# A change to a kernel

A Trainium2 kernel in raw Bass. Each change is traced through the code before it is run; then its result is given, and at the end why.

## The inputs

From the reference program:

~~~python
D_MODEL = 1024
BATCH = 1
SEQ = 2048
DEPTH = 2
DEC_BATCH = 8
DEC_SEQ = 1
PAST_LEN = 16384
PAGE_SIZE = 128
N_EVEN = (DEPTH + 1) // 2
N_ODD = DEPTH // 2
RMS_EPS = 1e-6
NORM_EPS = 1e-5
RET_HEADS = 4
RET_DK = D_MODEL // RET_HEADS // 2
RET_DV = D_MODEL // RET_HEADS
RET_QK_WIDTH = RET_HEADS * RET_DK
RET_V_WIDTH = RET_HEADS * RET_DV
RET_CHUNK = 128
ROPE_BASE = 10000.0
S5_GROUP = 16
S5_WIDTH = D_MODEL
S5_GROUPS = S5_WIDTH // S5_GROUP
S5_STATE = 64
S5_DT_MIN = 1e-3
S5_DT_MAX = 1e-1
HG_HEAD_DIM = 128
HG_WIDTH = D_MODEL
HG_HEADS = HG_WIDTH // HG_HEAD_DIM
HG_CHUNK = 64
MIX0_WIDTH = RET_V_WIDTH + S5_WIDTH
IN0_WIDTH = 2 * RET_QK_WIDTH + 2 * RET_V_WIDTH + 2 * S5_WIDTH
SPLIT0 = (RET_QK_WIDTH, 2 * RET_QK_WIDTH, 2 * RET_QK_WIDTH + RET_V_WIDTH,
          2 * RET_QK_WIDTH + 2 * RET_V_WIDTH, 2 * RET_QK_WIDTH + 2 * RET_V_WIDTH + S5_WIDTH)
IN1_WIDTH = 4 * HG_WIDTH
kernel_name = "retnet_s5_hgrn2_hybrid_step"
~~~

The reference program's inputs, by name, type and shape:

~~~text
x_prompt: float32 [1, 2048, 1024]
x_sample: float32 [8, 1, 1024]
state_ret: float32 [1, 8, 4, 128, 256]
state_s5_re: float32 [1, 8, 64, 64]
state_s5_im: float32 [1, 8, 64, 64]
state_hgrn: float32 [1, 8, 8, 128, 128]
norm_w: float32 [2, 1024]
final_norm_w: float32 [1024]
w_in0: float32 [1, 1024, 5120]
ret_gn_w: float32 [1, 1024]
s5_lam_re: float32 [1, 64, 64]
s5_lam_im: float32 [1, 64, 64]
s5_log_dt: float32 [1, 64]
s5_b_re: float32 [1, 64, 64, 16]
s5_b_im: float32 [1, 64, 64, 16]
s5_c_re: float32 [1, 64, 16, 64]
s5_c_im: float32 [1, 64, 16, 64]
s5_d: float32 [1, 1024]
s5_glu_w: float32 [1, 1024, 1024]
s5_glu_b: float32 [1, 1024]
w_out0: float32 [1, 2048, 1024]
w_in1: float32 [1, 1024, 4096]
hg_lower_bounds: float32 [2, 1024]
hg_norm_w: float32 [1, 1024]
w_out1: float32 [1, 1024, 1024]
~~~

## The kernel

This version passes the check below. Parts that the changes do not touch are left out, as marked.

~~~python
from contextlib import ExitStack, contextmanager
import concourse.bass as bass
from concourse import mybir
F32 = mybir.dt.float32
F32R = mybir.dt.float32r
ACT = mybir.ActivationFunctionType
ALU = mybir.AluOpType
P = 128
D = 1024
KD = D // P
T = 2048
NT = T // P
NS = 8
TT = T + NS
BLK = 512
BLOCKS = [(b, c0, min(TT, (TT // 8 * (b + 1) + 4) // 5 * 8) - c0)
          for b, c0 in enumerate((TT // 8 * b + 4) // 5 * 8 for b in range(5))]
NB = len(BLOCKS)
RH, HH = 4, 8
CREDIT = 16
# ... lines 21 to 30 left out
YCH = UCH - NS - 1
XC = CHH + 1
COLS = (HALF + NS, HALF)
HBLOCKS = (((0, 344), (344, 344), (688, 344)), ((0, 512), (512, 512)))
N_U, N_P0 = KD, 40
# ... lines 36 to 43 left out
def pipelined(eng, front, back, count=NT):
    front(0, 0, 0)
    with eng.Fori(0, count // 2 - 1) as i:
        front(i * 2 + 1, i, 1)
        back(i * 2, i, 0)
        front(i * 2 + 2, i + 1, 0)
        back(i * 2 + 1, i, 1)
    front(count - 1, count // 2 - 1, 1)
    back(count - 2, count // 2 - 1, 0)
def tile_steps(eng, step):
    step((0, 0, 0), None)
    step((1, 0, 1), (0, 0, 0))
    with eng.Fori(0, NT // 2 - 1) as i:
# ... lines 57 to 62 left out
    def sem(name):
        made.append(nc.alloc_semaphore(name=f"{tag}_{name}"))
        return made[-1]
# ... lines 66 to 68 left out
def project(nc, tag, prelude, src, weights, n_strips, dst, consts, glu=None):
    with ExitStack() as ctx:
        def sb(name, shape, dt=F32):
            return ctx.enter_context(nc.sbuf_tensor(f"{tag}_{name}", shape, dt))
        sem = ctx.enter_context(semaphores(nc, tag))
        norm = prelude == "norm"
        h_hi = sb("h_hi", [P, KD, TT], F32R)
        h_lo = sb("h_lo", [P, KD, TT], F32R)
        w_raw = [sb(f"w_raw{i}", [P, KD, P]) for i in range(2)]
        w_hi = [sb(f"w_hi{i}", [P, KD, P], F32R) for i in range(2)]
        w_lo = [sb(f"w_lo{i}", [P, KD, P], F32R) for i in range(2)]
        if norm:
            xt = [sb(f"xt{i}", [P, D]) for i in range(2)]
            xn = [sb(f"xn{i}", [P, D]) for i in range(2)]
            ident = sb("ident", [P, P])
            wrow = sb("wrow", [P, D])
            stat = [sb(f"stat{i}", [P, 3]) for i in range(2)]
            eps = sb("eps", [P, 1])
        out_flat = [sb(f"out{i}", [P, 2 * L8 * YCH])[:] for i in range(2)]
        if glu:
            bias = sb("bias", [P, KD])
            gate = [sb(f"gate{i}", [P, 2 * L8 * YCH]) for i in range(2)]
            sig = [sb(f"sig{i}", [P, BLK]) for i in range(2)]
        psum = ctx.enter_context(nc.psum_tensor(f"{tag}_psum", [P, 8, BLK], F32))
        const_ld = sem("const_ld")
        x_ld = [sem(f"x_ld{i}") for i in range(4)]
        w_ld = [sem(f"w_ld{i}") for i in range(2)]
        g_ld = [sem(f"g_ld{i}") for i in range(2)]
        stored = [sem(f"stored{i}") for i in range(2)]
        sq_done, rms_done, rstd_done, eps_set = sem("sq_done"), sem("rms_done"), sem("rstd_done"), sem("eps_set")
        xn_done, tp_done, hi_done, lo_done = sem("xn_done"), sem("tp_done"), sem("hi_done"), sem("lo_done")
        w_hi_done, w_lo_done = sem("w_hi_done"), sem("w_lo_done")
        blk_done, ev_done = sem("blk_done"), sem("ev_done")
        gate_done, y_done, yg_done = sem("gate_done"), sem("y_done"), sem("yg_done")
# ... lines 103 to 108 stand in the diff
            return out_flat[k % 2] if k % 4 < 2 else gate[k % 2][:]
        def y_views(k):
            stage = staged(k).rearrange("p (h t c) -> p h t c", h=2, c=YCH)
            return [((hf * HALF, (hf + 1) * HALF, L8), stage[:, hf, :, 0:CHH].rearrange("p t c -> p c t"))
                    for hf in range(2)] + \
                [((T, TT, 1), stage[:, 0, 0:1, CHH + 1:YCH].rearrange("p t c -> p c t"))]
        block = ctx.enter_context(nc.Block())
        @block.sync
        def _(sp):
            for par in range(2):
                sp.dma_start(w_raw[par][:], weights[par]).then_inc(w_ld[par], 16)
            if norm:
                sp.dma_start(wrow[:], src["w"].unsqueeze(0).broadcast_to([P, D])).then_inc(const_ld, 16)
                sp.dma_start(ident[:], consts["ident"]).then_inc(const_ld, 16)
            if glu:
                sp.dma_start(bias[:], glu["bias"]).then_inc(const_ld, 16)
            def load_x(t, use, par, n):
                sp.wait_ge(xn_done, t + 1)
                sp.dma_start(xt[par][0:n, :], x_tile(t, n)).then_inc(x_ld[par], 16)
            if norm:
                with sp.Fori(0, NT // 2) as i:
# ... lines 130 to 132 left out
            else:
                for k in range(KD):
                    if k >= 4:
                        sp.wait_ge(lo_done, k - 3)
                    sp.dma_start(staged(k).rearrange("p (h n) -> p h n", h=2), src["y"][k]).then_inc(x_ld[k % 4], 16)
            def raw_strip(i, par):
                sp.wait_ge(w_lo_done, i * 2 + (par + 3))
                sp.dma_start(w_raw[par][:], weights[i * 2 + (par + 2)]).then_inc(w_ld[par], 16)
            def gate_strip(i, par):
                if glu:
                    sp.wait_ge(yg_done, (i * 2 + par) * NB + NB)
                    sp.dma_start(gate[par][:, 0:T].rearrange("p (t c) -> p t c", c=P),
                                 glu["z"][:, :, bass.ds(i * 2 + (par + glu["gate0"]), 1), :]
                                 .rearrange("t p s c -> p t (s c)")).then_inc(g_ld[par], 16)
                    sp.dma_start(gate[par][:, T:TT],
                                 glu["zs"][:, bass.ds(i * 2 + (par + glu["gate0"]), 1), :]
                                 .rearrange("p s c -> p (s c)")).then_inc(g_ld[par], 16)
            if glu:
                sp.wait_ge(lo_done, KD)
            with sp.Fori(0, n_strips // 2 - 1) as i:
# ... lines 153 to 155 left out
            for par in range(2):
                gate_strip(n_strips // 2 - 1, par)
        @block.gpsimd
        def _(pool):
            pool.sem_inc(w_lo_done, 2)
            with pool.Fori(0, n_strips // 2) as i:
                for par in range(2):
                    pool.wait_ge(w_ld[par], i * 16 + 16)
                    pool.wait_ge(blk_done, i * (2 * NB) + (par + 1) * NB)
                    pool.sem_inc(waited, 1)
                    pool.tensor_copy(w_hi[par][:], w_raw[par][:]).then_inc(w_hi_done, 1)
                    pool.wait_ge(w_hi_done, i * 2 + (par + 1))
                    pool.tensor_tensor(w_lo[par][:], w_raw[par][:], w_hi[par][:].bitcast(F32),
                                       ALU.subtract).then_inc(w_lo_done, 1)
        @block.scalar
        def _(act):
            for par in range(2):
                act.sem_inc(stored[par], CREDIT)
            if not glu:
                act.sem_inc(ev_done, NB)
            def square(t, i, par, n=P):
                act.wait_ge(x_ld[par], i * 16 + 16)
                act.wait_ge(tp_done, t + 1)
                act.activation(xn[par][0:n, :], xt[par][0:n, :], ACT.Square, scale=D ** -0.5,
# ... lines 180 to 183 left out
            def high(t, i, par, n=P):
                act.wait_ge(tp_done, t + 3)
                cols = slice(T, TT) if n < P else bass.ds(i * (2 * P) + par * P, P)
                act.activation(h_hi[:, :, cols], tp_view(par, n), ACT.Copy).then_inc(hi_done, 1)
            if norm:
                act.wait_ge(eps_set, 1)
                pipelined(act, square, high)
                square(NT, NT // 2, 0, NS)
                high(NT - 1, NT // 2 - 1, 1)
                high(NT, NT // 2, 0, NS)
            else:
                for k in range(KD):
                    act.wait_ge(x_ld[k % 4], 16 * (k // 4 + 1))
                    for d, s in y_views(k):
                        ins = act.activation(h_hi[:, k, :][:, d[0]:d[1]].rearrange("p (c t) -> p c t", t=d[2]),
                                             s, ACT.Copy)
                        ins.then_inc(hi_done, 1)
            def strip(i, s, par, stores):
# ... lines 202 to 208 stand in the diff
                eng.dma_start(dst["z"][:, :, bass.ds(s, 1), :].rearrange("t p s c -> p t (s c)"),
                              out_flat[par][:, 0:T].rearrange("p (t c) -> p t c", c=P))\
                    .then_inc(stored[par], 16)
                eng.dma_start(dst["zs"][:, bass.ds(s, 1), :].rearrange("p s c -> p (s c)"),
                              out_flat[par][:, T:TT]).then_inc(stored[par], 16)
            if glu:
                act.wait_ge(const_ld, 16)
                with act.Fori(0, n_strips // 2) as i:
                    for par in range(2):
                        s = i * 2 + par
                        act.wait_ge(g_ld[par], i * 32 + 32)
                        act.activation(gate[par][:, 0:TT], gate[par][:, 0:TT], ACT.Silu).then_inc(gate_done, 1)
                        for b, c0, n in BLOCKS:
# ... lines 222 to 228 stand in the diff
                for par in range(2):
                    act.wait_ge(stored[par], 32 * (n_strips // 2) + CREDIT)
            else:
                with act.Fori(0, n_strips // 2) as i:
                    for par in range(2):
                        strip(i, i * 2 + par, par, i * 32 + CREDIT)
                for par in range(2):
                    act.wait_ge(stored[par], 32 * (n_strips // 2) + CREDIT)
        @block.vector
        def _(dve):
            def normalise(t, i, par, n=P):
                dve.wait_ge(rms_done, t + 1)
                dve.reciprocal(stat[par][0:n, 2:3], stat[par][0:n, 1:2]).then_inc(rstd_done, 1)
# ... lines 242 to 245 left out
            def low(t, i, par, n=P):
                dve.wait_ge(hi_done, t + 1)
                cols = slice(T, TT) if n < P else bass.ds(i * (2 * P) + par * P, P)
                dve.tensor_tensor(h_lo[:, :, cols], tp_view(par, n), h_hi[:, :, cols].bitcast(F32),
                                  ALU.subtract).then_inc(lo_done, 1)
            if norm:
                dve.memset(eps[:], RMS_EPS).then_inc(eps_set, 1)
                dve.sem_inc(xn_done, 2)
                dve.sem_inc(lo_done, 2)
                dve.wait_ge(const_ld, 32)
                pipelined(dve, normalise, low)
# ... lines 257 to 259 left out
            else:
                for k in range(KD):
                    dve.wait_ge(hi_done, 3 * (k + 1))
                    for d, s in y_views(k):
                        cols = slice(d[0], d[1])
                        ins = dve.tensor_tensor(
                            h_lo[:, k, :][:, cols].rearrange("p (c t) -> p c t", t=d[2]), s,
                            h_hi[:, k, :][:, cols].bitcast(F32).rearrange("p (c t) -> p c t", t=d[2]),
                            ALU.subtract)
                    ins.then_inc(lo_done, 1)
            if glu:
                dve.sem_inc(yg_done, 2 * NB)
                dve.wait_ge(lo_done, KD)
                with dve.Fori(0, n_strips // 2) as i:
                    for par in range(2):
                        s = i * 2 + par
                        dve.wait_ge(stored[par], i * 32 + CREDIT)
                        dve.wait_ge(gate_done, s + 1)
                        for b, c0, n in BLOCKS:
                            o = out_flat[par][:, c0:c0 + n]
                            dve.tensor_tensor(
                                o, h_hi[:, bass.ds(s, 1), c0:c0 + n].rearrange("p s c -> p (s c)").bitcast(F32),
                                h_lo[:, bass.ds(s, 1), c0:c0 + n].rearrange("p s c -> p (s c)").bitcast(F32),
                                ALU.add).then_inc(y_done, 1)
                            dve.wait_ge(y_done, s * (2 * NB) + (2 * b + 1))
                            dve.tensor_tensor(o, o, gate[par][:, c0:c0 + n], ALU.mult).then_inc(y_done, 1)
                            dve.wait_ge(y_done, s * (2 * NB) + (2 * b + 2))
                            dve.wait_ge(ev_done, s * NB + (b + 1))
                            dve.tensor_tensor(o, o, sig[b % 2][:, 0:n], ALU.mult).then_inc(yg_done, 1)
        @block.tensor
        def _(pe):
            pe.sem_inc(blk_done, 2 * NB)
            def norm_tile(t, par, n):
                pe.wait_ge(xn_done, t + 3)
                pe.wait_ge(lo_done, t + 1)
                for k in range(KD):
# ... lines 296 to 323 stand in the diff
def rounds(eng, n, body):
    if n == 1:
        body(0)
    else:
        with eng.Fori(0, n) as i:
            body(i)
def project_s5(nc, a, x_in, z, y_dram, out_p, out_s):
    PI = 3.141592653589793
    LP = L8 + 1
    N_S5 = 10
    IN = NS + 1 + CHH
    STEPS = 17
    EV, BLKS = 4, 6
    with ExitStack() as ctx:
        def sb(name, shape, dt=F32):
            return ctx.enter_context(nc.sbuf_tensor(f"p0_{name}", shape, dt))
        sem = ctx.enter_context(semaphores(nc, "p0"))
        def scratch(name, shape):
            return nc.dram_tensor(name, shape, F32, kind="Internal").ap()
        u_dram = scratch("u_s5", [2, KD, P // GC, L8, GC, UCH])
        kpad, kmat = scratch("kpad", [NG, GC, 2 * P]), scratch("kmat", [NG, P, P])
        wt_dram, g_dram = scratch("wt_s5", [NPAIR, P, 2, P]), scratch("g_s5", [NPAIR, P, 2, P])
        h_hi, h_lo = sb("h_hi", [P, KD, COLS[0]], F32R), sb("h_lo", [P, KD, COLS[0]], F32R)
        w_raw = [sb(f"w_raw{i}", [P, KD, P]) for i in range(2)]
        w_hi = [sb(f"w_hi{i}", [P, KD, P], F32R) for i in range(2)]
        w_lo = [sb(f"w_lo{i}", [P, KD, P], F32R) for i in range(2)]
        xt = [sb(f"xt{i}", [P, D]) for i in range(2)]
        xn = [sb(f"xn{i}", [P, D]) for i in range(2)]
        ident, wrow = sb("ident", [P, P]), sb("wrow", [P, D])
# ... lines 353 to 355 left out
        out_flat = [o[:].rearrange("p l c -> p (l c)") for o in out_buf]
# ... lines 357 to 401 left out
        ps = ctx.enter_context(nc.psum_tensor("p0_psum", [P, 8, BLK], F32))
        const_ld, s5_ld = sem("const_ld"), sem("s5_ld")
        x_ld, w_ld = [sem(f"x_ld{i}") for i in range(2)], [sem(f"w_ld{i}") for i in range(2)]
        stored = [sem(f"stored{i}") for i in range(2)]
        (sq_done, rms_done, rstd_done, eps_set, xn_done, tp_done, hi_done, lo_done, w_hi_done, w_lo_done, blk_done,
         ev_done, zeroed, waited) = (sem(n) for n in (
             "sq_done", "rms_done", "rstd_done", "eps_set", "xn_done", "tp_done", "hi_done", "lo_done", "w_hi_done",
             "w_lo_done", "blk_done", "ev_done", "zeroed", "waited"))
# ... lines 410 to 428 left out
        def stores_before(hf, s):
            return CREDIT + sum(store_units(h, k) for h in range(2) for k in range(s % 2, N_P0, 2) if (h, k) < (hf, s))
        block = ctx.enter_context(nc.Block())
        @block.sync
        def _(sp):
            for par in range(2):
                sp.dma_start(w_raw[par][:], a["w_in0"][par]).then_inc(w_ld[par], 16)
            sp.dma_start(wrow[:], a["norm_w"][0].unsqueeze(0).broadcast_to([P, D])).then_inc(const_ld, 16)
            sp.dma_start(ident[:], a["ident"]).then_inc(const_ld, 16)
            def load_x(hf, t, tile, n):
# ... lines 439 to 441 left out
                sp.dma_start(xt[no % 2][0:n, :], x_in["x"][tile, :, :] if n == P else x_in["s"])\
                    .then_inc(x_ld[no % 2], 16)
# ... lines 444 to 457 left out
            def load_unit(half, n, i, par):
                def at(n, per):
                    return slice(n * per, (n + 1) * per) if isinstance(n, int) else bass.ds(n * per, per)
# ... lines 461 to 466 left out
                sp.dma_start(u[par], u_dram[half, i, 2 * UP * par:2 * UP * (par + 1)].rearrange("g r ch c -> (r ch) g c"))\
                    .then_inc(slot_ld[par], 16)
            def strips(hf, s0, n, job):
                def two(i):
                    for par in range(2):
                        s = i * 2 + (s0 + par)
                        sp.wait_ge(w_lo_done, i * 2 + (hf * N_P0 + s0 + par + 1))
# ... lines 474 to 477 left out
                        if s0 < N_U:
                            sp.wait_ge(ev_done, i * (6 - 2 * hf) + (blocks_before(hf, s0 + par + 1) - BLKS + EV))
                            for k in range(P // GC):
                                sp.dma_start(u_dram[hf, s, k].rearrange("r ch c -> ch r c"),
                                             out_buf[par][k * GC:(k + 1) * GC, :, :]).then_inc(stored[par], 16)
# ... lines 483 to 499 left out
                with sp.Fori(0, NU // 2 - 1) as i:
                    two(i)
                two(NU // 2 - 1)
            def kmats():
                sp.wait_ge(zero_st, 16)
                for e in range(2):
                    sp.wait_ge(k_st[e], 16 * (NPAIR // 2) + CREDIT)
                    sp.wait_ge(g_st[e], 16 * (NPAIR // 2) + CREDIT)
                    sp.wait_ge(wt_st[e], 16 * (NPAIR // 2) + CREDIT)
# ... lines 509 to 511 left out
            for s0, n, job in STRETCHES[0]:
                if job == "unit":
                    kmats()
                    for par in range(2):
                        sp.wait_ge(stored[par], stores_before(0, N_U + par))
# ... lines 517 to 523 left out
            for s0, n, job in STRETCHES[1]:
                if job == "unit":
                    for par in range(2):
                        sp.wait_ge(stored[par], stores_before(1, N_U + par))
# ... lines 528 to 531 left out
            for par in range(2):
                sp.wait_ge(y_st[par], 64 * NU + CREDIT)
        @block.gpsimd
        def _(pool):
            for hf in range(2):
                with pool.Fori(0, N_P0 // 2) as i:
                    for par in range(2):
                        pool.wait_ge(w_ld[par], i * 16 + (16 * (N_P0 // 2) * hf + 16))
                        pool.wait_ge(blk_done, i * (6 - 2 * hf) + (blocks_before(hf, par) - (3, 2)[hf]))
                        pool.sem_inc(waited, 1)
                        pool.tensor_copy(w_hi[par][:], w_raw[par][:]).then_inc(w_hi_done, 1)
                        pool.wait_ge(w_hi_done, i * 2 + (N_P0 * hf + par + 1))
                        pool.tensor_tensor(w_lo[par][:], w_raw[par][:], w_hi[par][:].bitcast(F32),
                                           ALU.subtract).then_inc(w_lo_done, 1)
        @block.scalar
        def _(act):
            for par in range(2):
                act.sem_inc(stored[par], CREDIT)
                act.sem_inc(wt_st[par], CREDIT)
                act.sem_inc(y_st[par], CREDIT)
            act.sem_inc(ev_done, EV)
            act.sem_inc(wt_done, 2)
            act.sem_inc(y_done, 1)
            def square(hf, t, tile, n):
                no, par = no_of(hf, t), no_of(hf, t) % 2
                act.wait_ge(x_ld[par], 16 * (no // 2 + 1))
                if no >= 2:
                    act.wait_ge(tp_done, no - 1)
                act.activation(xn[par][0:n, :], xt[par][0:n, :], ACT.Square, scale=D ** -0.5,
# ... lines 561 to 564 left out
            def high(hf, t, tile, n):
                no, par = no_of(hf, t), no_of(hf, t) % 2
                act.wait_ge(tp_done, no + 1)
                if hf:
                    act.wait_ge(blk_done, blocks_before(0, N_P0 - 1) + (t * P + n - 1) // 344 + 1)
                act.activation(h_hi[:, :, t * P:t * P + n], tp_view(par, n), ACT.Copy).then_inc(hi_done, 1)
            def prelude(hf):
                tiles = tiles_of(hf)
                square(hf, *tiles[0])
# ... lines 574 to 577 left out
            def evict(hf, s0, i, par):
                act.wait_ge(stored[par], i * store_units(hf, s0) + stores_before(hf, s0 + par))
                for b, (c0, n) in enumerate(HBLOCKS[hf]):
                    act.wait_ge(blk_done, i * (6 - 2 * hf) + (blocks_before(hf, s0 + par) + b + 1))
                    bank = ps[:, b if hf == 0 else 2 * par + b, :]
                    if s0 >= N_U:
                        act.activation(out_flat[par][:, c0:c0 + n], bank[:, 0:n], ACT.Copy).then_inc(ev_done, 1)
# ... lines 585 to 592 left out
                    ins.then_inc(ev_done, 1)
                if s0 < N_U:
                    return
                act.wait_ge(ev_done, i * (6 - 2 * hf) + (blocks_before(hf, s0 + par + 1) - BLKS + EV))
                k = bass.ds(i * 2 + (s0 + par - N_U), 1) if not isinstance(i, int) else \
                    slice(i * 2 + s0 + par - N_U, i * 2 + s0 + par - N_U + 1)
                act.dma_start(z["z"][hf * NTH:(hf + 1) * NTH, :, k, :].rearrange("t p s c -> p t (s c)"),
                              out_flat[par][:, 0:HALF].rearrange("p (t c) -> p t c", c=P)).then_inc(stored[par], 16)
                if hf == 0:
                    act.dma_start(z["zs"][:, k, :].rearrange("p s c -> p (s c)"), out_flat[par][:, HALF:COLS[0]])\
                        .then_inc(stored[par], 16)
            def strips(hf, s0, n, job):
                def two(i):
                    for par in range(2):
                        evict(hf, s0, i, par)
                        if job == "setup":
                            for e in range(2):
                                at = 2 * (s0 - SETUP_0) + 2 * par + e
                                act.wait_ge(wt_mm, i * 4 + (at + 1))
                                act.wait_ge(wt_st[e], i * 32 + (16 * (at // 2) + CREDIT))
# ... lines 613 to 616 left out
                        if job == "unit":
                            act.wait_ge(y_mm, i * 2 + (NU * hf + par + 3))
                            act.wait_ge(y_st[par], i * 64 + (64 * (NU // 2) * hf + CREDIT))
# ... lines 620 to 648 left out
            for par in range(2):
                act.wait_ge(stored[par], stores_before(1, N_P0 - 2 + par) + 16)
        @block.vector
        def _(dve):
# ... lines 653 to 660 left out
            def low(hf, t, tile, n):
                no, par = no_of(hf, t), no_of(hf, t) % 2
                dve.wait_ge(hi_done, no + 1)
                cols = slice(t * P, t * P + n)
                dve.tensor_tensor(h_lo[:, :, cols], tp_view(par, n), h_hi[:, :, cols].bitcast(F32),
                                  ALU.subtract).then_inc(lo_done, 1)
            def prelude(hf):
                tiles = tiles_of(hf)
# ... lines 669 to 674 left out
            for par in range(2):
                dve.memset(out_flat[par], 0.0)
                dve.memset(w_apart[par][:], 0.0)
                dve.sem_inc(k_st[par], CREDIT)
                dve.sem_inc(g_st[par], CREDIT)
            dve.memset(zeros[:], 0.0).then_inc(zeroed, 1)
            dve.sem_inc(k_done, 2)
# ... lines 682 to 755 left out
            def further(k, jl, jn):
                shape = [P, jn, k]
                ta, tb, tc, td = (o[:, 0:jn * k].rearrange("p (j k) -> p j k", k=k) for o in (xt[0], xt[1], xn[0], xn[1]))
                js, near, far = slice(jl, jl + jn), slice(1, k + 1), slice(k + 1, 2 * k + 1)
# ... lines 760 to 768 left out
            while k < CHH:
                for part in range(max(1, k * NPAIR // D)):
                    jn = min(NPAIR, D // k)
# ... lines 772 to 782 left out
            def power_products(j, base, first, tmp, c):
                return dve.tensor_tensor(
                    tmp[c],
                    bcast(base[:, :, bass.ds(j, 1), :].rearrange("p c j h -> p c (j h)"), 2, L8),
                    bcast(bcast(power[:, bass.ds(j, 1), c, first:first + L8].rearrange("p j k -> p (j k)"), 1, 2), 3,
# ... lines 788 to 796 left out
            def tables(j, i, par):
# ... lines 798 to 803 left out
                for q in range(2):
                    rows = slice(q * NP, (q + 1) * NP)
# ... lines 806 to 810 left out
                dve.wait_ge(g_st[par], i * 16 + CREDIT)
                dve.wait_ge(prod_done, j * 3 + 3)
                for q in range(2):
                    rows = slice(q * NP, (q + 1) * NP)
# ... lines 815 to 817 left out
            def take_k(j, i, par):
                dve.wait_ge(k_mm, j + 3)
                dve.wait_ge(k_st[par], i * 16 + CREDIT)
# ... lines 821 to 824 left out
            pipelined(dve, tables, take_k, NPAIR)
            take_k(NPAIR - 1, NPAIR // 2 - 1, 1)
            def unit(half, i, par):
                base, pairs = i * (2 * STEPS) + (NU * half + par) * STEPS + 1, bass.ds(i * (2 * UP) + UP * par, UP)
                at = i * 2 + (NU * half + par)
# ... lines 830 to 842 left out
                if half == 0:
# ... lines 844 to 861 left out
                for q in range(2):
                    rows = slice(q * NP, (q + 1) * NP)
# ... lines 864 to 871 left out
            def units(half):
                with dve.Fori(0, NU // 2) as i:
                    for par in range(2):
                        unit(half, i, par)
            for e in range(2):
                dve.wait_ge(wt_st[e], 16 * (NPAIR // 2) + CREDIT)
                dve.wait_ge(g_st[e], 16 * (NPAIR // 2) + CREDIT)
            dve.wait_ge(k_done, NPAIR + 2)
            link(dve.memset(h_in[:, :, :, 0], 0.0))
            dve.sem_inc(step_done, 1)
            dve.sem_inc(hs_done, 1)
# ... lines 883 to 886 left out
        def _(pe):
            pe.sem_inc(blk_done, BLKS)
            pe.sem_inc(y_mm, 2)
            pe.sem_inc(k_mm, 2)
            pe.wait_ge(const_ld, 32)
            def prelude(hf):
                if hf:
                    pe.wait_ge(y_done, NU + 1)
                for t, _, n in tiles_of(hf):
                    no, par = no_of(hf, t), no_of(hf, t) % 2
                    pe.wait_ge(xn_done, no + 1)
                    if no >= 2:
                        pe.wait_ge(lo_done, no - 1)
                    for k in range(KD):
                        ins = pe.transpose(tp_view(par, n)[:, k, :], xn[par][0:n, k * P:(k + 1) * P], ident[0:n, 0:n])
                    ins.then_inc(tp_done, 1)
            def strip(hf, s0, i, par):
                pe.wait_ge(w_lo_done, i * 2 + (N_P0 * hf + s0 + par + 1))
                for b, (c0, n) in enumerate(HBLOCKS[hf]):
                    if s0 == 0 and par == 0:
                        pe.wait_ge(lo_done, min(no_of(hf, (c0 + n + P - 1) // P), no_of(hf, len(tiles_of(hf)))))
                    pe.wait_ge(ev_done, i * (6 - 2 * hf) + (blocks_before(hf, s0 + par) + b - BLKS + EV - 2))
                    bank = ps[:, b if hf == 0 else 2 * par + b, 0:n]
                    for k in range(KD):
                        for j, (wv, h) in enumerate(((w_hi, h_hi), (w_hi, h_lo), (w_lo, h_hi))):
                            ins = pe.matmul(bank, wv[par][:, k, :], h[:, k, c0:c0 + n],
                                            start=(k == 0 and j == 0), stop=(k == KD - 1 and j == 2))
                    ins.then_inc(blk_done, 1)
            def into(half, i, par):
                at = i * 2 + (NU * half + par)
                pe.wait_ge(slot_ld[par], i * 64 + (64 * (NU // 2) * half + 64))
# ... lines 918 to 925 left out
            def out(half, i, par):
                at = i * 2 + (NU * half + par)
# ... lines 928 to 936 left out
            def strips(hf, s0, n, job):
                def two(i):
                    for par in range(2):
                        if job == "unit":
                            into(hf, i, par)
                        strip(hf, s0, i, par)
# ... lines 943 to 970 left out
def combine(nc, tag, mix, n_k, w_out, x_in, x_out, final_w=None):
    with ExitStack() as ctx:
        def sb(name, shape, dt=F32):
            return ctx.enter_context(nc.sbuf_tensor(f"{tag}_{name}", shape, dt))
        sem = ctx.enter_context(semaphores(nc, tag))
        wo_hi = sb("wo_hi", [P, n_k, D], F32R)
        wo_lo = sb("wo_lo", [P, n_k, D], F32R)
        m_raw = [sb(f"m_raw{i}", [P, n_k, P]) for i in range(2)]
        m_hi = [sb(f"m_hi{i}", [P, n_k, P], F32R) for i in range(2)]
        m_lo = [sb(f"m_lo{i}", [P, n_k, P], F32R) for i in range(2)]
        xi = [sb(f"xi{i}", [P, D]) for i in range(2)]
        xo = [sb(f"xo{i}", [P, D]) for i in range(2)]
        if final_w is not None:
            wrow = sb("wrow", [P, D])
            stat = [sb(f"stat{i}", [P, 3]) for i in range(2)]
            eps = sb("eps", [P, 1])
# ... lines 987 to 1001 stand in the diff
        block = ctx.enter_context(nc.Block())
        @block.sync
        def _(sp):
            if final_w is not None:
                sp.dma_start(wrow[:], final_w.unsqueeze(0).broadcast_to([P, D])).then_inc(const_ld, 16)
            for k in range(n_k):
# ... lines 1008 to 1021 stand in the diff
            def tile(t, i, par, n):
                pool.wait_ge(m_hi_done, t + 1)
                pool.tensor_tensor(m_lo[par][:, :, 0:n], m_raw[par][:, :, 0:n],
                                   m_hi[par][:, :, 0:n].bitcast(F32), ALU.subtract).then_inc(m_lo_done, 1)
            tiles(pool, tile)
# ... lines 1027 to 1033 stand in the diff
                for half in range(2):
                    cols = slice(half * BLK, (half + 1) * BLK)
                    for k in range(n_k):
                        for j, (m, w) in enumerate(((m_hi, wo_hi), (m_hi, wo_lo), (m_lo, wo_hi))):
# ... lines 1038 to 1044 stand in the diff
                dve.memset(eps[:], RMS_EPS).then_inc(eps_set, 1)
            for k in range(n_k):
                dve.wait_ge(w_hi_done, k + 1)
                dve.tensor_tensor(wo_lo[:, k, :], slots[k % len(slots)],
                                  wo_hi[:, k, :].bitcast(F32), ALU.subtract).then_inc(w_lo_done, 1)
            dve.sem_inc(sum_done, 2)
            if final_w is not None:
                dve.wait_ge(const_ld, 16)
            def tile(t, i, par, n):
                dve.wait_ge(mm_done, t + 3)
                dve.wait_ge(stored[par], i * 16 + CREDIT)
                dve.tensor_tensor(xo[par][0:n, :], psum[0:n, par, :, :].rearrange("p h c -> p (h c)"),
                                  xi[par][0:n, :], ALU.add).then_inc(sum_done, 1)
                if final_w is not None:
                    dve.wait_ge(rms_done, t + 1)
                    dve.reciprocal(stat[par][0:n, 2:3], stat[par][0:n, 1:2]).then_inc(rstd_done, 1)
                    dve.wait_ge(rstd_done, t + 1)
                    dve.scalar_tensor_tensor(out=xo[par][0:n, :], in0=xo[par][0:n, :],
                                             scalar=stat[par][0:n, 2:3], in1=wrow[0:n, :],
                                             op0=ALU.mult, op1=ALU.mult).then_inc(y_done, 1)
# ... lines 1065 to 1075 stand in the diff
                act.wait_ge(m_ld[par], i * 32 + 32)
                act.wait_ge(mm_done, t + 1)
                act.activation(m_hi[par][:, :, 0:n], m_raw[par][:, :, 0:n], ACT.Copy).then_inc(m_hi_done, 1)
            def finish(t, i, par, n=P):
                act.wait_ge(sum_done, t + 3)
                if final_w is not None:
                    act.activation(sq[par][0:n, :], xo[par][0:n, :], ACT.Square, scale=D ** -0.5,
                                   accum_out=stat[par][0:n, 0:1]).then_inc(sq_done, 1)
                    act.wait_ge(sq_done, t + 1)
                    act.activation(stat[par][0:n, 1:2], stat[par][0:n, 0:1], ACT.Sqrt, bias=eps[0:n, :])\
                        .then_inc(rms_done, 1)
# ... lines 1087 to 1094 stand in the diff
            act.wait_ge(stored[1], 16 * (NT // 2) + CREDIT)
def retention(nc, a, z, mix, out_p, out_s):
    gammas = [1.0 - 2.0 ** (-5.0 - h) for h in range(RH)]
    with ExitStack() as ctx:
        def sb(name, shape, dt=F32):
            return ctx.enter_context(nc.sbuf_tensor(f"rt_{name}", shape, dt))
        sem = ctx.enter_context(semaphores(nc, "rt"))
        ident, mask = sb("ident", [P, P]), sb("mask", [P, RH, P])
        q_decay, k_decay = sb("q_decay", [P, RH, P]), sb("k_decay", [P, RH])
        gn_w, eye8 = sb("gn_w", [P, KD]), sb("eye8", [P, NS, NS])
        raw = [sb(f"raw{i}", [P, 24, P]) for i in range(2)]
        rope = [sb(f"rope{i}", [P, 2, P]) for i in range(2)]
        cross = [sb(f"cross{i}", [P, 8, P]) for i in range(2)]
        rot = [sb(f"rot{i}", [P, 8, P]) for i in range(2)]
# ... lines 1109 to 1125 left out
        ps = ctx.enter_context(nc.psum_tensor("rt_psum", [P, 8, BLK], F32))
# ... lines 1127 to 1132 left out
        waited = sem("waited")
        ld = [sem(f"ld{i}") for i in range(2)]
        stored = [sem(f"stored{i}") for i in range(2)]
# ... lines 1136 to 1147 left out
        def _(sp):
# ... lines 1149 to 1162 left out
            def store(t, par):
                sp.wait_ge(mix_done, t + 1)
                sp.dma_start(mix["z"][t, :, 0:8, :], mixed[par][:]).then_inc(stored[par], 16)
            for par in range(2):
                sp.sem_inc(stored[par], CREDIT)
# ... lines 1168 to 1173 left out
            with sp.Fori(0, NT // 2 - 2) as i:
# ... lines 1175 to 1186 left out
            sp.dma_start(mix["zs"][:, 0:8, :], mixed[0][:, :, 0:NS]).then_inc(stored[0], 16)
            sp.wait_ge(stored[0], 16 * (NT // 2 + 1) + CREDIT)
            sp.wait_ge(stored[1], 16 * (NT // 2) + CREDIT)
# ... lines 1190 to 1226 left out
        def _(act):
            def take_v_and_gate(t, i, par, n):
                act.wait_ge(vt_done, t + 1)
                act.activation(v_nat[par][0:n, :, :].rearrange("p h (s c) -> p (h s) c", c=P), ps_v[0:n], ACT.Copy)\
# ... lines 1231 to 1253 left out
        def _(dve):
# ... lines 1255 to 1257 left out
            def turn(t, i, par, n):
# ... lines 1259 to 1261 left out
                for to, fro in ((slice(0, 64), slice(64, 128)), (slice(64, 128), slice(0, 64))):
# ... lines 1263 to 1265 left out
            def moments(t, par, n):
# ... lines 1267 to 1270 left out
                dve.sem_inc(waited, 1)
# ... lines 1272 to 1282 left out
            def mix_o(t, i, par, n):
                dve.wait_ge(ot_done, t + 1)
                dve.wait_ge(gate_done, t + 1)
                dve.wait_ge(stored[par], i * 16 + CREDIT)
# ... lines 1287 to 1418 left out
def hgrn(nc, a, z, mix, out_p, out_s):
    SUB = 32
    NSUB = P // SUB
    MID = SUB // 2 - 1
    with ExitStack() as ctx:
        def sb(name, shape, dt=F32):
            return ctx.enter_context(nc.sbuf_tensor(f"hg_{name}", shape, dt))
        def two(name, shape, dt=F32):
            return [sb(f"{name}{i}", shape, dt) for i in range(2)]
        sem = ctx.enter_context(semaphores(nc, "hg"))
# ... lines 1429 to 1457 left out
        ld, stored = [sem(f"ld{i}") for i in range(2)], [sem(f"stored{i}") for i in range(2)]
# ... lines 1459 to 1472 left out
        def _(sp):
# ... lines 1474 to 1482 left out
            def store(t, par):
                sp.wait_ge(mix_done, t + 1)
                sp.dma_start(mix["z"][t, :, :, :], mixed[par][:]).then_inc(stored[par], 16)
            for par in range(2):
                sp.sem_inc(stored[par], CREDIT)
# ... lines 1488 to 1508 left out
            sp.dma_start(mix["zs"], mixed[0][:, :, 0:NS]).then_inc(stored[0], 16)
            sp.wait_ge(stored[0], 16 * (NT // 2 + 1) + CREDIT)
            sp.wait_ge(stored[1], 16 * (NT // 2) + CREDIT)
# ... lines 1512 to 1549 left out
        def _(act):
# ... lines 1551 to 1565 left out
            def step(front, back):
                if back:
                    b, _, b_par = back
                    act.wait_ge(kt_mm, b + 1)
                    act.activation(k_nat[b_par][:], ps_s, ACT.Copy).then_inc(k_done, 1)
                    act.wait_ge(it_mm, b + 1)
                    act.activation(i_nat[b_par][:], ps_turn, ACT.Copy).then_inc(i_done, 1)
# ... lines 1573 to 1601 left out
            act.activation(i_nat[0][0:NS, :, :], ps_turn[0:NS, :, :], ACT.Copy).then_inc(i_done, 1)
            act.wait_ge(kt_mm, NT + 1)
            act.activation(k_nat[0][0:NS, :, :], ps_o[0:NS, :, :], ACT.Copy).then_inc(k_done, 1)
# ... lines 1605 to 1611 left out
        def _(dve):
# ... lines 1613 to 1690 left out
            def mix_o(t, i, par, n):
                dve.wait_ge(ot_mm, t + 1)
                dve.wait_ge(gate_done, t + 1)
                dve.wait_ge(stored[par], i * 16 + CREDIT)
# ... lines 1695 to 1723 left out
        def _(pe):
# ... lines 1725 to 1735 left out
            def step(front, back):
# ... lines 1737 to 1752 left out
                for h in range(HH):
                    for j in range(NSUB):
                        cols = slice(j * SUB, (j + 1) * SUB)
# ... lines 1756 to 1805 left out
def program(nc, a, o):
# ... lines 1807 to 1818 left out
    project(nc, "pg", "y5", {"y": y5.rearrange("h (k p) l c -> k p h (l c)", p=P)}, a["glu_w"], KD,
            {"z": m0["z"], "zs": m0["zs"], "first": KD}, consts,
            glu={"bias": a["glu_b"], "z": z0["z"], "zs": z0["zs"], "gate0": 24})
# ... lines 1822 to 1855 left out
def tables():
    import numpy as np
    f = np.float32
    half = P // 2
# ... lines 1860 to 1897 left out
~~~

## The check

Each version is built for the chip and then run in the instruction-level simulator with its race detector on. The run must end, and the outputs must be finite and agree with the reference within bounds. A version can fail by a data race, a semaphore race, a deadlock, NaN or inf, wrong values, a read of memory that it has not written, or a refusal by the build. The simulator fills memory that was never written with NaN and refuses most reads of bytes that still belong to an earlier tile. The race detector takes semaphore waits and drains, with what follows from them, as order. Queue order serves between TensorE's matmuls and transposes, except in the row-tile case below; on another engine it does not order a compute instruction's write after an earlier compute instruction's read, whatever the distance. It also counts as data races, when nothing orders them, two engines on one PSUM bank and 32-partition quadrant, reads included; two matmuls from different row tiles of one tiling mode into one bank and quadrant; and two Pool instructions in which different Q7 cores both read or both write the same 16 partitions, the cores being counted from each operand's start partition. A wait on an engine's compute instruction covers its earlier compute instructions. Most reads of SBUF or PSUM bytes last written under another tensor's name are refused, padding included.

## Change 1, to the kernel above

~~~diff
--- before.py
+++ after.py
@@ -103,6 +103,8 @@
         waited = sem("waited")
         def x_tile(t, n):
             return src["x"][t, :, :] if n == P else src["s"]
+        def bank_of(b):
+            return (4 + b) % 8
         def tp_view(par, n):
             return psum[:, 2 * par:2 * par + 2, :].rearrange("p b (k c) -> p (b k) c", c=P)[:, :, 0:n]
         def staged(k):
@@ -202,7 +204,7 @@
                 act.wait_ge(stored[par], stores)
                 for b, c0, n in BLOCKS:
                     act.wait_ge(blk_done, s * NB + (2 * NB + b + 1))
-                    act.activation(out_flat[par][:, c0:c0 + n], psum[:, b, 0:n], ACT.Copy).then_inc(ev_done, 1)
+                    act.activation(out_flat[par][:, c0:c0 + n], psum[:, bank_of(b), 0:n], ACT.Copy).then_inc(ev_done, 1)
                 act.wait_ge(ev_done, s * NB + 2 * NB)
                 send(act, par, s)
             def send(eng, par, s):
@@ -222,7 +224,7 @@
                             act.wait_ge(blk_done, s * NB + (2 * NB + b + 1))
                             act.wait_ge(yg_done, s * NB + (2 * NB - 1 + b))
                             act.sem_inc(waited, 1)
-                            act.activation(sig[b % 2][:, 0:n], psum[:, b, 0:n], ACT.Sigmoid,
+                            act.activation(sig[b % 2][:, 0:n], psum[:, bank_of(b), 0:n], ACT.Sigmoid,
                                            bias=bias[:, bass.ds(s, 1)]).then_inc(ev_done, 1)
                         act.wait_ge(yg_done, s * NB + 3 * NB)
                         send(act, par, s + dst["first"])
@@ -296,28 +298,50 @@
                     ins = pe.transpose(psum[:, 2 * par + k // 4, (k % 4) * P:(k % 4) * P + n],
                                        xn[par][0:n, k * P:(k + 1) * P], ident[0:n, 0:n])
                 ins.then_inc(tp_done, 1)
+            def products(b, c0, n, k, par=0):
+                for j, (w, h) in enumerate(((w_hi, h_hi), (w_hi, h_lo), (w_lo, h_hi))):
+                    ins = pe.matmul(psum[:, bank_of(b), 0:n], w[par][:, k, :], h[:, k, c0:c0 + n],
+                                    start=(k == 0 and j == 0), stop=(k == KD - 1 and j == 2))
+                return ins
             if norm:
                 pe.sem_inc(tp_done, 2)
                 pe.wait_ge(const_ld, 32)
-                with pe.Fori(0, NT // 2) as i:
-                    for par in range(2):
-                        norm_tile(i * 2 + par, par, P)
-                norm_tile(NT, 0, NS)
-            pe.wait_ge(lo_done, NT + 3 if norm else KD)
-            with pe.Fori(0, n_strips // 2) as i:
+                tiles_done = 0
+                for b, c0, n in BLOCKS:
+                    need = min(NT + 1, (c0 + n + P - 1) // P)
+                    while tiles_done < min(NT + 1, need + 1):
+                        norm_tile(tiles_done, tiles_done % 2, P if tiles_done < NT else NS)
+                        tiles_done += 1
+                    pe.wait_ge(w_lo_done, 3)
+                    pe.wait_ge(ev_done, b + 1)
+                    pe.wait_ge(lo_done, need + 2)
+                    for k in range(KD):
+                        ins = products(b, c0, n, k)
+                    ins.then_inc(blk_done, 1)
+            else:
+                pe.wait_ge(w_lo_done, 3)
+                for k in range(KD):
+                    pe.wait_ge(lo_done, k + 1)
+                    for b, c0, n in BLOCKS:
+                        if k == 0:
+                            pe.wait_ge(yg_done, NB + b + 1)
+                        ins = products(b, c0, n, k)
+                        if k == KD - 1:
+                            ins.then_inc(blk_done, 1)
+            def strip(s, par):
+                pe.wait_ge(w_lo_done, s + 3)
+                for b, c0, n in BLOCKS:
+                    if glu:
+                        pe.wait_ge(yg_done, s * NB + (NB + b + 1))
+                    else:
+                        pe.wait_ge(ev_done, s * NB + (b + 1))
+                    for k in range(KD):
+                        ins = products(b, c0, n, k, par)
+                    ins.then_inc(blk_done, 1)
+            strip(1, 1)
+            with pe.Fori(1, n_strips // 2) as i:
                 for par in range(2):
-                    s = i * 2 + par
-                    pe.wait_ge(w_lo_done, s + 3)
-                    for b, c0, n in BLOCKS:
-                        if glu:
-                            pe.wait_ge(yg_done, s * NB + (NB + b + 1))
-                        else:
-                            pe.wait_ge(ev_done, s * NB + (b + 1))
-                        for k in range(KD):
-                            for j, (w, h) in enumerate(((w_hi, h_hi), (w_hi, h_lo), (w_lo, h_hi))):
-                                ins = pe.matmul(psum[:, b, 0:n], w[par][:, k, :], h[:, k, c0:c0 + n],
-                                                start=(k == 0 and j == 0), stop=(k == KD - 1 and j == 2))
-                        ins.then_inc(blk_done, 1)
+                    strip(i * 2 + par, par)
 SETUP_0 = 6
 UP = 2
 NU = NPAIR // UP
@@ -987,15 +1011,15 @@
             sq = [sb(f"sq{i}", [P, D]) for i in range(2)]
         psum = ctx.enter_context(nc.psum_tensor(f"{tag}_psum", [P, 2, 2, BLK], F32))
         const_ld = sem("const_ld")
-        slots = [m[:, k:k + KD, :].rearrange("p k c -> p (k c)") for m in m_raw for k in range(0, n_k, KD)]
-        slots += [x[:] for x in xi + xo]
+        staging = [sb(f"staging{i}", [P, D]) for i in range(3)]
+        slots = [x[:] for x in staging + xi + xo]
         w_ld, m_ld = [sem(f"w_ld{i}") for i in range(len(slots))], [sem(f"m_ld{i}") for i in range(2)]
         stored = [sem(f"stored{i}") for i in range(2)]
         w_hi_done, w_lo_done, m_hi_done, m_lo_done = (sem(n) for n in ("w_hi_done", "w_lo_done", "m_hi_done", "m_lo_done"))
         mm_done, sum_done, sq_done, rms_done, rstd_done, y_done, eps_set = (
             sem(n) for n in ("mm_done", "sum_done", "sq_done", "rms_done", "rstd_done", "y_done", "eps_set"))
-        def tiles(eng, body):
-            with eng.Fori(0, NT // 2) as i:
+        def tiles(eng, body, first=0):
+            with eng.Fori(first, NT // 2) as i:
                 for par in range(2):
                     body(i * 2 + par, i, par, P)
             body(NT, NT // 2, 0, NS)
@@ -1008,14 +1032,18 @@
                 if k >= len(slots):
                     sp.wait_ge(w_lo_done, k - len(slots) + 1)
                 sp.dma_start(slots[k % len(slots)], w_out[k * P:(k + 1) * P, :]).then_inc(w_ld[k % len(slots)], 16)
+                if k < 2:
+                    sp.dma_start(m_raw[k][:], mix["z"][k, :, :, :]).then_inc(m_ld[k], 16)
             sp.wait_ge(w_lo_done, n_k)
+            for par in range(2):
+                sp.dma_start(xi[par][:], x_in["x"][par, :, :]).then_inc(m_ld[par], 16)
             def tile(t, i, par, n):
                 sp.wait_ge(m_lo_done, t + 1)
                 src, x = (mix["z"][t, :, :, :], x_in["x"][t, :, :]) if n == P else (mix["zs"], x_in["s"])
                 sp.dma_start(m_raw[par][:, :, 0:n], src).then_inc(m_ld[par], 16)
                 sp.wait_ge(sum_done, t + 1)
                 sp.dma_start(xi[par][0:n, :], x).then_inc(m_ld[par], 16)
-            tiles(sp, tile)
+            tiles(sp, tile, 1)
         @block.gpsimd
         def _(pool):
             pool.sem_inc(m_lo_done, 2)
@@ -1027,7 +1055,17 @@
         @block.tensor
         def _(pe):
             pe.sem_inc(mm_done, 2)
-            pe.wait_ge(w_lo_done, n_k)
+            for k in range(n_k):
+                pe.wait_ge(w_lo_done, k + 1)
+                for par in range(2):
+                    pe.wait_ge(m_lo_done, par + 3)
+                    for half in range(2):
+                        cols = slice(half * BLK, (half + 1) * BLK)
+                        for j, (m, w) in enumerate(((m_hi, wo_hi), (m_hi, wo_lo), (m_lo, wo_hi))):
+                            ins = pe.matmul(psum[:, par, half, :], m[par][:, k, :], w[:, k, cols],
+                                            start=(k == 0 and j == 0), stop=(k == n_k - 1 and j == 2))
+                    if k == n_k - 1:
+                        ins.then_inc(mm_done, 1)
             def tile(t, i, par, n):
                 pe.wait_ge(m_lo_done, t + 3)
                 pe.wait_ge(sum_done, t + 1)
@@ -1038,7 +1076,7 @@
                             ins = pe.matmul(psum[0:n, par, half, :], m[par][:, k, 0:n], w[:, k, cols],
                                             start=(k == 0 and j == 0), stop=(k == n_k - 1 and j == 2))
                 ins.then_inc(mm_done, 1)
-            tiles(pe, tile)
+            tiles(pe, tile, 1)
         @block.vector
         def _(dve):
             if final_w is not None:
@@ -1065,11 +1103,14 @@
             tiles(dve, tile)
         @block.scalar
         def _(act):
+            for par in range(2):
+                act.sem_inc(stored[par], CREDIT)
             for k in range(n_k):
                 act.wait_ge(w_ld[k % len(slots)], 16 * (k // len(slots) + 1))
                 act.activation(wo_hi[:, k, :], slots[k % len(slots)], ACT.Copy).then_inc(w_hi_done, 1)
-            for par in range(2):
-                act.sem_inc(stored[par], CREDIT)
+                if k < 2:
+                    act.wait_ge(m_ld[k], 16)
+                    act.activation(m_hi[k][:], m_raw[k][:], ACT.Copy).then_inc(m_hi_done, 1)
             if final_w is not None:
                 act.wait_ge(eps_set, 1)
             def high(t, i, par, n=P):
@@ -1087,8 +1128,17 @@
                     act.wait_ge(y_done, t + 1)
                 dst = x_out["x"][t, :, :] if n == P else x_out["s"]
                 act.dma_start(dst, xo[par][0:n, :]).then_inc(stored[par], 16)
-            pipelined(act, high, finish)
+            high(2, 1, 0)
+            finish(0, 0, 0)
+            high(3, 1, 1)
+            finish(1, 0, 1)
+            with act.Fori(1, NT // 2 - 1) as i:
+                high(i * 2 + 2, i + 1, 0)
+                finish(i * 2, i, 0)
+                high(i * 2 + 3, i + 1, 1)
+                finish(i * 2 + 1, i, 1)
             high(NT, NT // 2, 0, NS)
+            finish(NT - 2, NT // 2 - 1, 0)
             finish(NT - 1, NT // 2 - 1, 1)
             finish(NT, NT // 2, 0, NS)
             act.wait_ge(stored[0], 16 * (NT // 2 + 1) + CREDIT)
~~~

### Trace

1. Hunks in order.
 - `bank_of(b) = (4 + b) % 8` is added to `project`: blocks 0..4 go to banks 4,5,6,7,0.
 - `strip` and the glu sigmoid on ScalarE read `bank_of(b)`.
 - The TensorE body of `project`: strip 0 is interleaved with the norm tiles (norm) or runs k outermost (glu). `strip(1, 1)` follows, then `Fori(1, n_strips // 2)`.
 - `combine`: three `staging` tensors [P, D] are added, `slots` = staging + xi + xo (7), and `tiles` takes `first`.
 - `combine` sync: m_raw 0 and 1 load early, and xi loads after all w_lo.
 - `combine` TensorE: tiles 0 and 1 run k outermost. ScalarE: m_hi for tiles 0 and 1 early, CREDIT moved up, the pipeline unrolled.

2. Block geometry. TT = 2056 and TT//8 = 257, so starts are (257b+4)//5*8: b=0 gives 0, b=1 52*8=416, b=2 103*8=824, b=3 155*8=1240, b=4 206*8=1648. The b=4 end is min(2056, 257*8)=2056. Sizes are 416, 408, 416, 408, 408, each within a 512-column bank.

3. Norm prelude banks. `tp_view(par)` covers banks 2par and 2par+1, so transposes use banks 0..3. Blocks 0..3 use 4..7 and are clear of them. Block 4 uses bank 0. Its `need` is min(17, (2056+127)//128=17) = 17, all tiles are emitted before it, and it waits `lo_done >= 19`. Credit 2 plus 17 tiles makes 19, so VectorE has finished every tile; the low pass waits hi_done t+1, so ScalarE's reads of banks 0 and 1 are done too. Bank 0 is free.

4. Does interleaving deadlock the norm pipeline? Block 0: need = (416+127)//128 = 4, so tiles 0..4 are emitted, then a wait `lo_done >= 6`, tiles 0..3. The ScalarE order is front(t+1), back(t): `high(3)` comes after `square(4)`, which waits `tp_done >= 5`, that is credit 2 plus tiles 0..2. VectorE `normalise(4)` precedes `low(3)` and feeds xn_done, which norm_tile(4) needs. Tile 4's transposes need lo_done 5 (low 2). `low(3)` waits only hi(3), which waits tp_done 6 (tile 3). All closes with tiles 0..4 issued. Does `square(5)` stand before high(3)? Order is front(4), back(3), front(5), so no. Block 1: end 824, need 7, tiles to 7, wait 9. Block 2: 1240, need 10, wait 12. Block 3: 1648, need 13, wait 15. The same pattern holds.

5. Strip 0 weights: `w_lo_done >= 3` is credit 2 plus strip 0; its increment follows Pool's wait on w_hi_done. Pool waits blk_done par 0 >= 5 and par 1 >= 10, with credit 10. `const_ld` (32) feeds both TensorE and VectorE as before. The wait `ev_done >= b+1` meets ScalarE's credit NB = 5, reaching 5 at b=4. That credit is issued before its loops. No circle.

6. The ev_done increments alongside strip 0: ScalarE starts `strip` only after all highs, and each needs blk_done 10+b+1. The norm highs do not wait on blk_done. Good. Strip 1 waits `ev_done >= 5 + b + 1`: strip 0's block b evicted, which frees that bank. With i=1, strip 2 waits 10+b+1. Counts match the old formula `s * NB + (b + 1)`.

7. h_hi reads in block b: covered tiles 0..need-1 by lo_done, which follows hi_done. Block 4 includes columns 2048..2056, tile 16, covered. TensorE reads of h_hi beside ScalarE writes of later tiles touch other columns. `norm_tile` rewriting banks 0..3 still carries lo_done t+1.

8. Glu path, k outermost. `lo_done >= k+1`: VectorE increments once per k, and the three view writes precede it; the last instruction's wait covers earlier ones. h_hi for k is ordered through hi_done 3(k+1). Five accumulation groups are open at once, in banks 4,5,6,7,0, one each, so `first_mm` clears only its own bank, as the Trainium skill's PSUM page requires. `yg_done >= NB + b + 1` is 6..10; VectorE adds 2*NB = 10, but that `sem_inc` stands after its k loop, `dve.sem_inc(yg_done, 2 * NB)`. TensorE waits at k=0 until VectorE ends its loop; VectorE waits only hi_done, ScalarE only x_ld, sync on lo_done. No circle, only lost overlap.

9. Can those yg waits be met by different increments? At strip 0 only the credit exists, since VectorE's next increments need ev_done, which needs blk_done. Later waits keep the old formula. Sigmoid: `blk_done >= s*NB + 11 + b` unchanged; strip s+1's block b waits yg_done s*NB+..., at s=1 value 10+b+1, meaning strip 0 block b multiplied, hence evicted.
 The gate buffers stage y for k%4>=2; `gate_strip` after `lo_done >= KD` is unchanged.

10. `combine` space: three [P, D] fp32 add 12 KiB. The printed tensors, n_k = 16: wo 2*64 KiB = 128; m_raw, m_hi, m_lo 6*8 = 48; xi, xo 4*4 = 16; staging 12. Sum 204 KiB. With final_w: wrow 4, sq 2*4 = 8, which is 216 for n_k = 16. Final layer: which n_k? hgrn's mix stores `mix["z"][t, :, :, :]` from HH = 8 heads, so the odd layer has n_k = 8: wo 64, m 24, xi/xo 16, staging 12, wrow 4, sq 8 = 128 KiB. The first layer, MIX0_WIDTH = 2048, n_k = 16, has no final_w: 204 KiB = 208,896 bytes. The limit is about 208 KiB = 212,992 bytes. Remaining about 4,000 bytes; stat and eps are allocated only with final_w, and the layer would be tag-local. Added in bytes: 131,072 + 49,152 + 16,384 + 12,288 = 208,896. It fits if no other tensor is held; the calls in `program` are left out, but `project` closes its ExitStack and the others use the same form.

11. `combine` slots: m_raw is no longer a slot, so its early load is free. Slot k%7 reload waits `w_lo_done >= k-6`; VectorE reads after w_hi_done, so ScalarE's read of the slot is covered. n_k=16, w_ld 16*(k//7+1): fine. m_ld[k] 16 from the early load, then xi loads 16 more: 32. The xi load comes after `w_lo_done >= n_k`, when no slot read remains. Could xi's 16 meet ScalarE's `m_ld >= 16` early? The xi load needs w_lo_done n_k, which needs w_hi_done for every k; ScalarE converts k=2 onward only after its m_ld waits, so the load follows them.

12. The early `m_hi` write has no earlier reader. Pool's tile(0) waits m_hi_done 1, m_raw loaded through ScalarE. `m_lo_done` credit 2: TensorE waits par+3 = 3, 4. VectorE's w_lo needs no TensorE. PSUM tiles par × half are four distinct banks, [P,2,2,BLK], groups open together, one per bank. mm_done reaches 3 after par 0 at k = n_k-1 and 4 after par 1; the increment sits on the half 1 last matmul, and matmuls complete in order.

13. Who orders xi before VectorE's sum for tiles 0 and 1? VectorE `tile` waits mm_done t+3 and stored, not m_ld. Formerly `high(t)` waited `m_ld >= i*32 + 32`, before m_hi_done, Pool's m_lo, TensorE and mm_done, so xi was covered. Now tile 0's chain passes only `m_ld[0] >= 16`, that is m_raw. xi[0] is loaded after w_lo_done n_k, and TensorE's last matmuls wait the same count. VectorE's sum of tile 0 reads `xi[0]` with no wait on that DMA. `high(2)` waits `m_ld[0] >= 32+32`, too late and not upstream of tile 0's sum. No line closes it.

14. What shows first? VectorE's read and the DMA write of xi[0] are unordered. In time the DMA costs about 2 µs while the last k costs twelve 512-column matmuls of both tiles, a few µs at most; either way the detector sees no order. xi was last written as a slot under the same name, so it is not unwritten. The sync queue's reload for tile 2 is ordered by `sum_done`, but the first load is not. Is an m_ld wait possible in VectorE's left-out lines? Its printed body is whole: before the sum, `tile` waits only mm_done and stored.

15. Weighing. The `project` changes close. In `combine` the `xi` read for tiles 0 and 1 lost its ordering when m_ld 32 was split into 16 + 16 with only the first waited. This stands on every schedule. The forecast is a data race on xi.

Verdict before the run: it fails with a data race (chance of passing: 4 in 100).

### Result

The version failed with a data race.

~~~text
RaceCondition: Single-core race (core 0)
READ(c0_xi0) without proper synchronization with prior op WRITE(c0_xi0) that updates c0_m_ld0 to 32, but this READ only waited on c0_m_ld0 >= 16 since its last clear or decrement (161 increments before that are not counted). The prior op is SDMA packets on HWDGE queue of SP (qSPDynamicHW) engines 0,1,2,3,4,5,6,7,8,9,10,11,12,13,14,15 (#553 on engine 0).
Prior Instruction I-6726 :  SP DMACopy wait:S[c0_w_lo_done]>=16 out=[dt.float32@c0_xi0_set:[[1024, 128], [1, 1024]]] in=[dt.float32@in_x_prompt_set:[[1024, 128], [1, 1024]]] queue=qSPDynamicHW mode=Copy oob_is_err=True cce_op=AluOpType.bypass single_packet=False ant_dge_precooked=True  update:S[c0_m_ld0]+=16
Current Instruction I-7395 : DVE TensorTensor wait:S[c0_stored0]>=R[DVE_tmp_7392] out=[dt.float32@c0_xo0_set:[[1024, 128], [1, 1024]]] in=[dt.float32@c0_psum_set:[[2048, 128], [1, 1024]], dt.float32@c0_xi0_set:[[1024, 128], [1, 1024]]] op=AluOpType.add  update:S[c0_sum_done]++1
~~~

## Trying a fix

Step 13 found it: the READ of `c0_xi0` is VectorE's sum, its chain passes only `m_ld >= 16`, while the xi load brings `c0_m_ld0` to 32. VectorE must wait for 32, and tile 2's m_raw load, on the same semaphore, must not supply that count.

~~~diff
--- before.py
+++ after.py
@@ -1038,4 +1038,6 @@
             for par in range(2):
                 sp.dma_start(xi[par][:], x_in["x"][par, :, :]).then_inc(m_ld[par], 16)
+            for par in range(2):
+                sp.wait_ge(m_ld[par], 32)
             def tile(t, i, par, n):
                 sp.wait_ge(m_lo_done, t + 1)
@@ -1087,4 +1089,6 @@
                                   wo_hi[:, k, :].bitcast(F32), ALU.subtract).then_inc(w_lo_done, 1)
             dve.sem_inc(sum_done, 2)
+            for par in range(2):
+                dve.wait_ge(m_ld[par], 32)
             if final_w is not None:
                 dve.wait_ge(const_ld, 16)
~~~

VectorE now waits for both loads of each parity before its first sum. Sync waits for the same 32 before tile 2's m_raw load, so no later increment can stand in. Neither wait closes a circle: the xi loads need only `w_lo_done >= n_k`, already produced by then. Later tiles keep the order through `high`. No memory is added. The remaining risk is a hidden fault in the norm path of `project` or the second `combine`; their counts close on recounting. Chance of passing: 88 in 100.

The patched version passed the check.

The run confirms that the race on `xi` is gone and that no second fault follows in this check; the patched version was not run on a chip. The patch cures the fault and keeps the change. It gives up some overlap: sync holds tile 2's `m_raw` load until both `xi` loads have landed, and VectorE's first sum waits for `xi[1]` too. The run did not test the two waits apart.

## Why change 1 failed

The rule is in the Trainium skill's DMA page: only a DMA's full count means that its data has landed, so, unless another wait or a drain, with what follows from them, orders it after its load, a reader must wait, directly or through its chain, for the count that includes its own load.

In the passing kernel `act.wait_ge(m_ld[par], i * 32 + 32)` in `high` stood before tile 0's `m_hi_done`, and so upstream of the sum.

On a chip nothing orders the sum after the load, so stale `xi` could be added; how often is not run.

The trace in hindsight. Steps 13 and 14 decided it, and both hold.

Step 10 rested on left-out lines for `n_k` and on no other tensor being held. The failing run already reached the simulator, which settled the doubt about the build and space. The `project` steps are borne out by the patched version, which passed with those hunks unchanged.

To carry over. When two loads that shared one semaphore count are split so that an early consumer waits only for the first, check that every reader of the second buffer still has a wait on its load, directly or through the chain it relied on.
